# A change to a kernel

A Trainium2 kernel in Tile for eight cores. Each change is traced through the code before it is run; then its result is given, and at the end why.

## The inputs

From the reference program:

~~~python
D_MODEL = 2048
BATCH = 1
SEQ = 512
DEPTH = 1
CHUNK = 64
N_META = 16
D_RWKV = 1024
RWKV_HEAD = 64
N_RWKV_HEADS = D_RWKV // RWKV_HEAD
D_DECAY_LORA = 64
D_AAA_LORA = 64
D_CONV = 1024
CONV_GROUP = 64
CONV_WIDTH = 3
RMS_EPS = 1e-6
LNX_EPS = 64e-5
RW_COLS = 4 * D_RWKV + D_DECAY_LORA + D_AAA_LORA
CV_COLS = 4 * D_CONV
IN_COLS = RW_COLS + CV_COLS
D_MIX = D_RWKV + D_CONV
kernel_name = "hymba_rwkv7_shortconv_block"
_drawn_inputs = setup_float32
def setup_float32(seed: int = 0) -> dict:
    key = jax.random.key(0)
    ks = jax.random.split(key, 20)
    f32 = jnp.float32
    x = jax.random.normal(ks[0], (BATCH, SEQ, D_MODEL), f32)
    meta_tokens = jax.random.normal(ks[1], (N_META, D_MODEL), f32)
    norm_in_g = 1.0 + 0.05 * jax.random.normal(ks[2], (DEPTH, D_MODEL), f32)
    w_in = jax.random.normal(ks[3], (DEPTH, D_MODEL, IN_COLS), f32) * D_MODEL ** -0.5
    mu_shift = jax.random.uniform(ks[4], (DEPTH, RW_COLS), f32)
    w0 = jax.random.uniform(ks[5], (DEPTH, D_RWKV), f32, minval=-6.0, maxval=1.0)
    w_lora_up = jax.random.normal(ks[6], (DEPTH, D_DECAY_LORA, D_RWKV), f32) * D_DECAY_LORA ** -0.5
    a0 = 0.1 * jax.random.normal(ks[7], (DEPTH, D_RWKV), f32)
    a_lora_up = jax.random.normal(ks[8], (DEPTH, D_AAA_LORA, D_RWKV), f32) * D_AAA_LORA ** -0.5
    k_k = 0.85 + 0.05 * jax.random.normal(ks[9], (DEPTH, D_RWKV), f32)
    k_a = 1.0 + 0.05 * jax.random.normal(ks[10], (DEPTH, D_RWKV), f32)
    r_k = 0.1 * jax.random.normal(ks[11], (DEPTH, N_RWKV_HEADS, RWKV_HEAD), f32)
    lnx_g = 1.0 + 0.05 * jax.random.normal(ks[12], (DEPTH, D_RWKV), f32)
    lnx_b = 0.01 * jax.random.normal(ks[13], (DEPTH, D_RWKV), f32)
    conv_w = jax.random.normal(ks[14], (DEPTH, CONV_WIDTH, D_CONV), f32) * CONV_WIDTH ** -0.5
    w_out = jax.random.normal(ks[15], (DEPTH, D_MIX, D_MODEL), f32) * D_MIX ** -0.5
    norm_f_g = 1.0 + 0.05 * jax.random.normal(ks[16], (D_MODEL,), f32)
    return {"x": x, "meta_tokens": meta_tokens, "norm_in_g": norm_in_g, "w_in": w_in,
            "mu_shift": mu_shift, "w0": w0, "w_lora_up": w_lora_up, "a0": a0,
            "a_lora_up": a_lora_up, "k_k": k_k, "k_a": k_a, "r_k": r_k,
            "lnx_g": lnx_g, "lnx_b": lnx_b, "conv_w": conv_w, "w_out": w_out,
            "norm_f_g": norm_f_g}
def setup_float32(seed=0):
    import zlib
    import numpy as np
    out = dict(_drawn_inputs(seed))
    spreads = {}
    factors = {'w_lora_up': 3.754,
     'a0': 5.063,
     'k_k': 12.272,
     'k_a': 3.761,
     'lnx_g': 3.981,
     'lnx_b': 28.445}
    for name, (base, spread) in spreads.items():
        noise = np.random.default_rng([zlib.crc32(name.encode()), seed]).standard_normal(out[name].shape)
        drawn = base * np.exp(spread * noise) if base else spread * noise
        out[name] = __import__('jax').numpy.asarray(drawn.astype(out[name].dtype))
    for name, factor in factors.items():
        out[name] = (out[name] * factor).astype(out[name].dtype)
    return out
def setup_inputs():
    return {k: jnp.asarray(v).astype(jnp.bfloat16) for k, v in setup_float32(0).items()}
~~~

## The kernel

This version passes the check below. Parts that the changes do not touch are left out, as marked.

~~~python
import numpy as np
import ml_dtypes
from concourse import mybir
import concourse.bass as bass
from concourse.libnrt import PhysicalAddress, get_dma_mask_from_physical
SH = ("core_a", "core_b", "hbm")
GROUPS = [list(range(8))]
BF = mybir.dt.bfloat16
F32 = mybir.dt.float32
AF = mybir.ActivationFunctionType
ALU = mybir.AluOpType
L, NM, D = 528, 16, 2048
HL = 264
def input_shard_spec():
    return {
        "w0": (None, SH), "a0": (None, SH), "k_k": (None, SH), "k_a": (None, SH),
        "r_k": (None, SH, None), "lnx_g": (None, SH), "lnx_b": (None, SH),
        "conv_w": (None, None, SH), "w_lora_up": (None, None, SH), "a_lora_up": (None, None, SH),
        "w_out": (None, None, SH), "norm_f_g": (SH,),
    }
def _consts():
    c = {}
# ... lines 23 to 33 left out
    c["i64"] = i64; c["cen"] = cen; c["mn"] = mn; c["mb"] = mb; c["mi"] = mi
    bo = np.zeros((128, 128)); bo[:64, :64] = 1; bo[64:, 64:] = 1
    c["bones"] = bo; c["bmean"] = bo / 64
    off, cur = {}, 0
    for k, v in c.items():
        off[k] = (cur, v.shape[1]); cur += v.shape[1]
    return np.concatenate(list(c.values()), 1), off
def _select():
    s = np.zeros((8, 82, 66 + 32))
    for r in range(8):
        for t in range(66):
            s[r, t if r else (t - 16 if t >= 16 else 66 + t), t] = 1
        s[r, :32, 66:] = np.eye(32)
    return s.reshape(8 * 82, 98)
def _peer(arm, r):
    node_base = arm.logical - arm.logical % 8
    for q in range(8):
        pa = PhysicalAddress.from_phys(arm.pa.host_device_id * 8 + q, node_id=arm.node_id_4)
        if pa.to_logical() == node_base + r:
            return pa
def kernel(tc, ins, outs):
    nc = tc.nc
    V, S, P, T = nc.vector, nc.scalar, nc.gpsimd, nc.tensor
    pid = nc.partition_id()
    out = outs[0]
    x, meta, w_in = ins["x"][0], ins["meta_tokens"], ins["w_in"][0]
    cst, off = _consts()
    cdram = nc.inline_tensor(cst.astype(ml_dtypes.bfloat16), name="cst_tab")
    sdram = nc.inline_tensor(_select().astype(ml_dtypes.bfloat16), name="sel_tab")
    from contextlib import ExitStack
    with ExitStack() as es:
# ... lines 65 to 67 left out
        pr = es.enter_context(tc.psum_pool(name="pr", bufs=1))
        es.enter_context(tc.manual_schedule(engines={mybir.EngineType.PE, mybir.EngineType.Activation, mybir.EngineType.DVE}))
        def tl(name, shape, dt=BF):
            return sb.tile(shape, dt, name=name)
        def pslot(name, shape, dt=F32):
            return pp.tile(shape, dt, name=name, tag="pp")
        def pbank(name, shape, tag, dt=F32):
            return pr.tile(shape, dt, name=name, tag=tag)
        def after(late, *early):
            for e in early:
                tc.add_manual_dep(late.ins, e.ins.name, mybir.DependencyInfo(mybir.DependencyClass.NoSync, mybir.DependencyReason.DATA), reason="order")
        LNEXP, EXPTANH = "natural_log_exp_and_others", "exp_and_others"
        def table(name, prev):
            i = S.preload_act_table_set(name)
            after(i, prev)
            return i
        S.preload_act_table_set(LNEXP)
        warm = tl("warm", [128, 256])
        V.memset(warm[:], 1.0)
        pwm = pslot("pwm", [128, 2, 512])
        for i in range(30):
            T.matmul(pwm[:, i % 2, 0:256], lhsT=warm[:, 0:128], rhs=warm[:], start=True, stop=True)
        xm = tl("xm", [82, D])
        sel = tl("sel", [82, 98])
        prg = tl("prg", [16, 128])
        prow = tl("prow", [16, 128])
        ct = tl("ct", [128, cst.shape[1]])
        C = {k: ct[:, o:o + n] for k, (o, n) in off.items()}
        dma = nc.sync.dma_start
        wv = w_in.rearrange("(k p) c -> p k c", p=128)
        colbase = {"r": 0, "k": 1024, "v": 2048, "g": 3072, "Bg": 4224, "Cg": 5248, "hc": 6272, "gc": 7296}
        wt = {}
        mine = tl("mine", [128, 16, 66]); zsb = tl("zsb", [128, 66])
        wlo = tl("wlo", [128, 256]); aglo = tl("aglo", [128, 8, 256])
        def loadw(j, gate=None, parts=1):
            wt[j] = wk.tile([128, 16, 128], BF, name=f"w_{j}", tag="w", bufs=5)
            if gate is not None:
                V.tensor_copy(wt[j][0:1, 0, 0:1], gate)
            for i in range(parts):
                ks = slice(16 // parts * i, 16 // parts * (i + 1))
                dma(out=wt[j][:, ks], in_=wv[:, ks, bass.ds(pid * 128 + colbase[j], 128)])
        sdma, gdma = S.dma_start, P.dma_start
        V.memset(prow[:], 0.0)
        before = nc.s_assert_within(pid * 66 - ((pid + 7) >> 3) * 16, 0, 446, skip_runtime_bounds_check_because="66 r - 16 for r in 1..7, 0 for r = 0")
        dma(out=xm[0:66, :], in_=x[bass.ds(before, 66), :])
        sdma(out=xm[66:82, :], in_=meta[:, :])
        sdma(out=prg[:], in_=ins["norm_in_g"][0].rearrange("(k c) -> k c", c=128))
        sdma(out=prow[4:5, :], in_=ins["mu_shift"][:, 4096:4224])
        dma(out=sel[:], in_=sdram[bass.ds(pid * 82, 82), :])
        sdma(out=prow[5:6, :], in_=ins["w0"][:, :])
        loadw("k")
        loadw("v")
        dma(out=wlo[:].rearrange("p (j c) -> p j c", j=2), in_=w_in[bass.ds(pid * 256, 256), 4096:4224].rearrange("(j p) c -> p j c", p=128))
        dma(out=prow[0:4, :], in_=ins["mu_shift"][0, 0:4096].rearrange("(j c) -> j c", j=4)[:, bass.ds(pid * 128, 128)])
        gdma(out=prow[9:10, :], in_=ins["r_k"][:].rearrange("a h n -> a (h n)"))
        gdma(out=prow[10:11, :], in_=ins["lnx_g"][:, :])
        gdma(out=prow[11:12, :], in_=ins["lnx_b"][:, :])
        gdma(out=prow[12:15, :], in_=ins["conv_w"][0])
        for j, nm in enumerate(["a0", "k_k", "k_a"]):
            dma(out=prow[6 + j:7 + j, :], in_=ins[nm][:, :])
        lup = tl("lup", [128, 128])
        dma(out=lup[0:64, :], in_=ins["w_lora_up"][0])
        dma(out=lup[64:128, :], in_=ins["a_lora_up"][0])
        def late_loads():
            loadw("r", zsb[0:1, 0:1], 2)
            dma(out=ct[:], in_=cdram[:, :])
            for j in ["hc", "Cg", "g", "gc", "Bg"]:
                loadw(j)
        def last_loads():
            V.tensor_copy(wo[0:1, 0, 0:1], hc[0:1, 0:1])
            dma(out=xres[:], in_=x.rearrange("(i p) c -> p i c", p=128)[:, :, bass.ds(pid * 256, 256)])
            dma(out=gf[:], in_=ins["norm_f_g"][:].unsqueeze(0).to_broadcast([128, 256]))
            dma(out=wo[:], in_=ins["w_out"][0].rearrange("(k p) c -> p k c", p=128))
        wo = tl("wo", [128, 16, 256])
        xres = tl("xres", [128, 4, 256])
        gf = tl("gf", [128, 256])
        agh = [tl(f"agh{j}", [128, 8, 4, 66]) for j in range(4)]
        agz = tl("agz", [128, 8, 66])
        mix, ag = {}, {}
        MK = [("c", 0), ("c", 1), ("r", 0), ("r", 1)]
        for b, hf in MK:
            mix[b, hf] = tl(f"mix{b}{hf}", [128, 256])
            ag[b, hf] = tl(f"ag{b}{hf}", [128, 8, 256])
        gb = [tl(f"gb{i}", [128, 8, 258], mybir.dt.uint16) for i in range(4)]
        gbB, gbF = [t[:].bitcast(BF) for t in gb], [t[:].bitcast(F32) for t in gb]
        cc = es.enter_context(tc.collective(replica_groups=GROUPS, sems=14,
                                            shared_outs=[aglo[:]] + [t[:] for t in agh] + [agz[:]] + [ag[k][:] for k in MK] + [t[:] for t in gb]))
        sem = dict(zip(["lo", "h0", "h1", "h2", "h3", "z"] + MK + [0, 1, 2, 3], cc.sems))
        def gather(key, dst, src):
            inc = cc.remote_dma_broadcast_einops(dst, src, remote_sem=sem[key], repeat="R p f -> S p R f")
            cc.wait_inc(sem[key], inc, acquire=[dst])
        epsb = tl("epsb", [128, 3], F32)
        V.memset(epsb[:, 0:1], 1e-6)
        V.memset(epsb[:, 1:2], 64e-5)
        V.memset(epsb[:, 2:3], 12.0 * float(np.log(2.0)))
        eps_in, eps_ln, b_kk = epsb[:, 0:1], epsb[:, 1:2], epsb[:, 2:3]
        smask = tl("smask", [128, L])
        P.memset(smask[:], 1.0)
        P.memset(smask[:, 0:1], 0.0)
        P.memset(smask[:, 16:L:64], 0.0)
        ss = tl("ss", [82, 2], F32)
        junk = tl("junk", [128, 2, 1024])
        S.activation(junk[0:82, 0], xm[:, 0:1024], AF.Square, accum_out=ss[:, 0:1])
        V.scalar_tensor_tensor(junk[0:82, 1], in0=xm[:, 1024:2048], scalar=1.0, in1=xm[:, 1024:2048], op0=ALU.mult, op1=ALU.mult, accum_out=ss[:, 1:2])
        rs = tl("rs", [82, 1], F32)
        V.tensor_scalar(rs[:], ss[:, 0:1], ss[:, 1:2], D * 1e-6, op0=ALU.add, op1=ALU.add)
        S.activation(rs[:], rs[:], AF.Ln, scale=1.0 / D)
        rs_i = S.activation(rs[:], rs[:], AF.Exp, scale=-0.5)
        dh = tl("dh", [82, 66]); dl = tl("dl", [82, 66])
        V.tensor_scalar(dh[:], sel[:, 0:66], rs[:], None, op0=ALU.mult)
        V.scalar_tensor_tensor(dl[:], in0=sel[:, 0:66], scalar=rs[:], in1=dh[:], op0=ALU.mult, op1=ALU.subtract)
        psg = pbank("psg", [128, 16], "b2", BF)
        T.transpose(psg[:], prg[:], sel[0:16, 66:82])
        gin = tl("gin", [128, 16], F32)
        V.tensor_copy(gin[:], psg[:])
        for j in range(4):
            pt = pr.tile([128, 4, 66], F32, name="xp", tag=["a1", "b1", "a2", "b2"][j])
            for kk in range(4):
                k = 4 * j + kk
                T.matmul(pt[:, kk], lhsT=xm[:, 128 * k:128 * k + 128], rhs=dh[:], start=True, stop=False)
                T.matmul(pt[:, kk], lhsT=xm[:, 128 * k:128 * k + 128], rhs=dl[:], start=False, stop=True)
            if j != 1:
                V.tensor_tensor(mine[:, 4 * j:4 * j + 4], in0=pt[:], in1=gin[:, 4 * j:4 * j + 4].unsqueeze(2).to_broadcast([128, 4, 66]), op=ALU.mult)
            else:
                for kk in range(4):
                    S.activation(mine[:, 4 * j + kk], pt[:, kk], AF.Copy, scale=gin[:, 4 * j + kk:4 * j + kk + 1])
                pre1 = table(EXPTANH, rs_i)
            gather(f"h{j}", agh[j][:].rearrange("p r k t -> p r (k t)"), mine[:, 4 * j:4 * j + 4].rearrange("p k t -> p (k t)"))
            if j == 1:
                gather("lo", aglo[:], wlo[:])
        pst = pbank("pst", [128, 16], "b1", BF)
        T.transpose(pst[:], prow[:], sel[0:16, 66:82])
        pwm = pslot("pwm", [128, 2, 512])
        for i in range(30):
            T.matmul(pwm[:, i % 2, 0:256], lhsT=warm[:, 0:128], rhs=warm[:], start=True, stop=True)
        prm = tl("prm", [128, 16], F32)
        V.tensor_copy(prm[:], pst[:])
        col = lambda j: prm[:, j:j + 1]
        mu1 = tl("mu1", [128, 5], F32)
        V.tensor_scalar(mu1[:], prm[:, 0:5], -1.0, 1.0, op0=ALU.mult, op1=ALU.add)
        hw = tl("hw", [128, 4], F32)
        V.tensor_scalar(hw[:], prm[:, 5:9], 0.5, None, op0=ALU.mult)
        ka1 = tl("ka1", [128, 1], F32)
        V.tensor_scalar(ka1[:], prm[:, 8:9], -0.5, 1.0, op0=ALU.mult, op1=ALU.add)
        kkh = tl("kkh", [128, 1], F32)
        V.tensor_scalar(kkh[:], prm[:, 7:8], 0.5, None, op0=ALU.mult)
        cwh = tl("cwh", [128, 3], F32)
        V.tensor_scalar(cwh[:], prm[:, 12:15], 0.5, None, op0=ALU.mult)
        bkk = tl("bkk", [128, 128]); kk2 = tl("kk2", [128, 1], F32)
        V.tensor_tensor(kk2[:], in0=prm[:, 7:8], in1=prm[:, 7:8], op=ALU.mult)
        h2 = lambda ap: ap.rearrange("p (a b) -> p a b", a=2)
        class Fill:
            todo, ps, k, late = [], None, 0, []
        def steps(ps, j, ks):
            for k in ks:
                for a in range(2):
                    T.matmul(ps[:, a, 0:HL].rearrange("p (r t) -> p r t", r=4), lhsT=wt[j][:, k, :], rhs=agh[k // 4][:, 4 * a:4 * a + 4, k % 4, :],
                             start=k == 0, stop=k == 15)
        def fill(n):
            for _ in range(n):
                if not Fill.todo:
                    return
                j, done = Fill.todo[0]
                if j == "Bg":
                    last(done)
                    continue
                if Fill.ps is None:
                    Fill.ps, Fill.k = pslot("psp", [128, 2, 512]), 0
                steps(Fill.ps, j, [Fill.k])
                Fill.k += 1
                if Fill.k == 16:
                    ps, Fill.ps = Fill.ps[:, :, 0:HL], None
                    Fill.todo.pop(0)
                    done(ps)
# ... lines 242 to 253 left out
        def shift(j, src, mi):
            t1 = wk.tile([128, L + 2], BF, name="t1")
            V.memset(t1[:, 0:1], 0.0)
            S.activation(h2(t1[:, 1:L + 1]), src, AF.Copy, scale=col(mi))
            o = p_[j]
            V.scalar_tensor_tensor(h2(o[:]), in0=src, scalar=mu1[:, mi:mi + 1], in1=h2(t1[:, 0:L]), op0=ALU.mult, op1=ALU.add)
            return o
        pad = {j: tl(f"pad_{j}", [128, 48 + L]) for j in ("v", "al", "be", "ka", "rho")}
        for j in ("v", "al", "be", "ka"):
            P.memset(pad[j][:, 0:48], 0.0)
        p_ = {j: tl(f"p_{j}", [128, L]) for j in ("lo", "k", "r", "g")}
        p_["v"] = pad["v"][:, 48:48 + L]
        kt, v_, r_, g_, lo = p_["k"], p_["v"], p_["r"], p_["g"], p_["lo"]
        sq = tl("sq", [128, L]); rho = pad["rho"][:, 48:48 + L]; kp = tl("kp", [128, L]); rk1 = tl("rk1", [128, 512]); rr = tl("rr", [128, 512])
        tg = tl("tg", [128, 512]); sg = tl("sg", [128, 512])
        tgc = tl("tgc", [128, L]); sgc = tl("sgc", [128, L]); hc = tl("hc", [128, L]); u = tl("u", [128, L])
        marks = {}
        cc3 = [tl(f"cc{j}", [128, 512]) for j in range(3)]
        c1 = tl("c1", [128, 512]); c2 = tl("c2", [128, 512])
        def done_r(ps):
            Fill.late.append(lambda: shift("r", ps, 0))
            Fill.late.append(products)
        def products():
            V.tensor_tensor(rho[:], in0=r_[:], in1=Pb[:, 1:L + 1], op=ALU.mult)
            S.activation(rr[:], r_[:, 16:L], AF.Copy, scale=col(9))
            P.tensor_tensor(rk1[:], in0=rr[:], in1=kp[:, 16:L], op=ALU.mult)
        def done_g(ps):
            Fill.late.append(lambda: shift("g", ps, 3))
            Fill.late.append(lambda: S.activation(tg[:], g_[:, 16:L], AF.Tanh, scale=0.5))
            Fill.late.append(gate)
        def gate():
            V.tensor_scalar(tg[:], tg[:], 0.5, 0.5, op0=ALU.mult, op1=ALU.add)
            V.tensor_tensor(sg[:], in0=tg[:], in1=g_[:, 16:L], op=ALU.mult)
        def flush():
            if Fill.late:
                Fill.late.pop(0)()
        def done_gc(ps):
            marks["gc"] = S.activation(h2(tgc[:]), ps, AF.Tanh, scale=0.5)
            Fill.late.append(lambda: V.scalar_tensor_tensor(h2(sgc[:]), in0=h2(tgc[:]), scalar=1.0, in1=ps, op0=ALU.add, op1=ALU.mult))
        def done_hc(ps):
            S.activation(h2(hc[:]), ps, AF.Copy)
            last_loads()
        def done_Cg(ps):
            Fill.late.append(lambda: V.tensor_tensor(h2(u[:]), in0=h2(hc[:]), in1=ps, op=ALU.mult))
            def scaled():
                for j, c in enumerate(cc3):
                    S.activation(c[:], u[:, 14 + j:L - 2 + j], AF.Copy, scale=cwh[:, j:j + 1])
            Fill.late += [scaled, taps]
        def taps():
            V.tensor_tensor(c1[:], in0=cc3[0][:], in1=cc3[1][:], op=ALU.add)
            V.tensor_tensor(c1[:], in0=c1[:], in1=cc3[2][:], op=ALU.add)
        def done_Bg(ps, a):
            if a == 0:
                while Fill.late:
                    flush()
                V.tensor_tensor(c2[:], in0=c1[:], in1=sgc[:, 16:L], op=ALU.mult)
                V.tensor_tensor(mix["c", 0][:], in0=c2[:, 0:256], in1=ps[0][:, 16:272], op=ALU.mult)
            else:
                V.tensor_tensor(mix["c", 1][:, 0:58], in0=c2[:, 256:314], in1=ps[0][:, 272:330], op=ALU.mult)
                V.tensor_tensor(mix["c", 1][:, 58:256], in0=c2[:, 314:512], in1=ps[1][:, 0:198], op=ALU.mult)
            gather(("c", a), ag["c", a][:], mix["c", a][:])
        Fill.todo = [("r", done_r), ("hc", done_hc), ("Cg", done_Cg), ("g", done_g), ("gc", done_gc), ("Bg", done_Bg)]
        psk, psv = (pslot("psp", [128, 2, 512]) for _ in range(2))
        for j in range(2):
            steps(psk, "k", range(4 * j, 4 * j + 4))
            steps(psv, "v", range(4 * j, 4 * j + 4))
        pz = pbank("pz", [128, 66], "a1")
        for k in range(16):
            T.matmul(pz[:], lhsT=aglo[:, k // 2, 128 * (k % 2):128 * (k % 2) + 128], rhs=mine[:, k], start=k == 0, stop=k == 15)
        V.tensor_copy(zsb[:], pz[:])
        gather("z", agz[:], zsb[:])
        late_loads()
        steps(psk, "k", range(8, 16))
        agzf = agz[:].rearrange("p r t -> p (r t)")
        shift("lo", h2(agzf), 4)
        shift("k", psk[:, :, 0:HL], 1)
        tw = tl("tw", [64, L])
        after(S.activation(tw[:], lo[0:64, :], AF.Tanh), pre1)
        V.tensor_tensor(sq[:], in0=kt[:], in1=kt[:], op=ALU.mult)
        V.tensor_scalar(bkk[:], C["bones"], kk2[:], None, op0=ALU.mult)
        steps(psv, "v", range(8, 12))
        th = tl("th", [128, L], F32); tha = tl("tha", [128, L])
        lw = tl("lw", [128, L], F32); cum = tl("cum", [128, L], F32)
        Pb = tl("Pb", [128, L + 2]); Pn = tl("Pn", [128, L]); PC = tl("PC", [128, 9], F32)
        V.memset(Pb[:, 0:1], 1.0)
        kPe = tl("kPe", [128, L])
        aa = tl("aa", [128, L]); fk = tl("fk", [128, L]); kaP = tl("kaP", [128, L]); fkP = tl("fkP", [128, L])
        al, be, ka = (pad[j][:, 48:48 + L] for j in ("al", "be", "ka"))
        c5 = float(0.5 * np.exp(-0.5))
        span = ((0, 272), (272, L))
        def lora(hf):
            t0, t1 = span[hf]
            sl = slice(t0, t1)
            for rows, src, dst, bi, tag in ((slice(0, 64), tw[:], th, 0, ("a1", "a2")[hf]), (slice(64, 128), lo[64:128, :], tha, 1, ("b1", "b2")[hf])):
                ps = pbank("pup", [128, t1 - t0], tag)
                T.matmul(ps[:], lhsT=lup[rows, :], rhs=src[:, sl], start=True, stop=True)
                i = S.activation(dst[:, sl], ps[:], AF.Tanh, scale=0.5, bias=hw[:, bi:bi + 1])
            return i
        ri = tl("ri", [128, L]); kr = tl("kr", [128, L])
        n2s = tl("n2s", [128, L], F32)
        def knorm(hf):
            sl = slice(*span[hf])
            n2 = pbank("n2", [128, span[hf][1] - span[hf][0]], ("a1", "b1")[hf])
            T.matmul(n2[:], lhsT=bkk[:], rhs=sq[:, sl], start=True, stop=True)
            V.tensor_scalar(n2s[:, sl], n2[:], 1e-24, None, op0=ALU.max)
        def kunit(hf):
            sl = slice(*span[hf])
            after(S.activation(n2s[:, sl], n2s[:, sl], AF.Ln, scale=float(2.0 ** 24)), pre2)
            i = S.activation(ri[:, sl], n2s[:, sl], AF.Exp, scale=-0.5, bias=b_kk)
            V.tensor_tensor(kr[:, sl], in0=kt[:, sl], in1=ri[:, sl], op=ALU.mult)
            return i
        def decay(hf):
            sl = slice(*span[hf])
            V.tensor_scalar(lw[:, sl], th[:, sl], -c5, -c5, op0=ALU.mult, op1=ALU.add)
            V.tensor_tensor_scan(cum[:, sl], smask[:, sl], lw[:, sl], 0.0, op0=ALU.mult, op1=ALU.add)
        def powers(hf):
            t0, t1 = span[hf]
            sl = slice(t0, t1)
            S.activation(Pb[:, 1 + t0:1 + t1], cum[:, sl], AF.Exp)
            S.activation(Pn[:, sl], cum[:, sl], AF.Exp, scale=-1.0)
            cs, c0, cn = (slice(16, 272, 64), 0, 5) if hf == 0 else (slice(272, L, 64), 5, 4)
            S.activation(PC[:, c0:c0 + cn], cum[:, 15 + 64 * c0:t1:64], AF.Exp)
            V.tensor_scalar(kPe[:, sl], Pb[:, sl], col(7), None, op0=ALU.mult)
            V.tensor_copy(kPe[:, cs], col(7).to_broadcast([128, 4]))
            E = V if hf == 0 else P
            E.tensor_scalar(aa[:, sl], tha[:, sl], kkh[:], kkh[:], op0=ALU.mult, op1=ALU.add)
            E.tensor_scalar(fk[:, sl], tha[:, sl], hw[:, 3:4], ka1[:], op0=ALU.mult, op1=ALU.add)
            E.tensor_tensor(kaP[:, sl], in0=aa[:, sl], in1=Pn[:, sl], op=ALU.mult)
            E.tensor_tensor(fkP[:, sl], in0=fk[:, sl], in1=Pn[:, sl], op=ALU.mult)
        def rates(hf):
            sl = slice(*span[hf])
            V.tensor_tensor(al[:, sl], in0=kr[:, sl], in1=kPe[:, sl], op=ALU.mult)
            V.tensor_tensor(be[:, sl], in0=kr[:, sl], in1=kaP[:, sl], op=ALU.mult)
            V.tensor_tensor(ka[:, sl], in0=kt[:, sl], in1=fkP[:, sl], op=ALU.mult)
        pre2 = table(LNEXP, lora(0))
        steps(psv, "v", range(12, 14))
        knorm(0)
        knorm(1)
        steps(psv, "v", range(14, 16))
        Fill.late.append(lambda: shift("v", psv[:, :, 0:HL], 2))
        decay(0)
        powers(0)
        kunit(0)
        rates(0)
        pre4 = table(EXPTANH, kunit(1))
        fill(6)
        after(lora(1), pre4)
        fill(2)
        hs = lambda h, n: slice(64 * h, 64 * h + n)
        class Grp:
            def __init__(g, gi, t0, n, c, tags):
                g.eff = 64 if gi else 16
                g.gi, g.t0, g.n, g.c, g.tags = gi, t0, n, c, tags
                g.ci = {0: 0, 1: 1, 2: 5}[gi]
                g.steps = 3 if gi == 2 else n
                g.rows = [hs(0, c), hs(1, c)] if c < 64 else [slice(0, 128)]
            def t(g, q):
                return slice(48 + g.t0 + q * g.c, 48 + g.t0 + (q + 1) * g.c)
            def ps(g, nm, shape, w):
                return pr.tile(shape, F32, name=nm, tag=g.tags[w])
            def sbt(g, nm, shape, bufs=1):
                return wk.tile(shape, BF, name=f"{nm}_{g.gi}", bufs=bufs)
            def each(g, fn):
                for q in range(g.n):
                    for h in range(2):
                        fn(q, hs(h, g.c), hs(h, 64))
            def inverse(g):
                n, c = g.n, g.c
                pN = g.ps("pN", [128, 2, n, c], 0)
                def f(q, o, ch):
                    T.matmul(pN[o, 0, q], lhsT=pad["al"][ch, g.t(q)], rhs=pad["be"][ch, g.t(q)], start=True, stop=True)
                    T.matmul(pN[o, 1, q], lhsT=pad["be"][ch, g.t(q)], rhs=pad["al"][ch, g.t(q)], start=True, stop=True)
                g.each(f)
                PQ = g.sbt("PQ", [128, 2, n, c], 2)
# ... lines 428 to 433 left out
                def f(q, o, ch):
                    T.matmul(pb_[o, q], lhsT=pad["ka"][ch, g.t(q)], rhs=pad["al"][ch, g.t(q)], start=True, stop=True)
                    T.matmul(pk[o, q], lhsT=pad["ka"][ch, g.t(q)], rhs=C["i64"][ch, :], start=True, stop=True)
                g.each(f)
                g.B3 = g.sbt("B3", [128, n, c])
                R = g.sbt("R", [128, n, c], 2)
# ... lines 440 to 449 left out
                    def f(q, o, ch):
                        T.matmul(pn[o, 0, q], lhsT=PQ[o, 1, q], rhs=PQ[o, 0, q], start=True, stop=True)
                        if kk == 2:
                            T.matmul(pn[o, 1, q], lhsT=PQ[o, 0, q], rhs=PQ[o, 1, q], start=True, stop=True)
# ... lines 454 to 458 left out
                PQ = square(PQ, 2)
# ... lines 460 to 467 left out
                while m_ < g.eff:
# ... lines 469 to 474 left out
                    R, PQ = Rn, Pn_
# ... lines 476 to 478 left out
            def values(g):
                n, c = g.n, g.c
                tv = g.ps("tv", [128, n, 64], 1)
                g.each(lambda q, o, ch: T.matmul(tv[o, q], lhsT=pad["v"][ch, g.t(q)], rhs=C["cen"][ch, :], start=True, stop=True))
                for rw in g.rows:
                    S.activation(g.tr[rw, 3], tv[rw], AF.Copy)
                yield
                lv = g.ps("lv", [128, n, 64], 1)
                LV = g.sbt("LV", [128, n, 64])
                g.each(lambda q, o, ch: T.matmul(lv[o, q], lhsT=g.B3[o, q], rhs=g.tr[o, 3, q], start=True, stop=True))
                for rw in g.rows:
                    S.activation(LV[rw], lv[rw], AF.Copy)
                yield
                pw = g.ps("pw", [128, 2, n, 64], 0)
                def f(q, o, ch):
                    T.matmul(pw[o, 0, q], lhsT=g.R[o, q], rhs=g.tr[o, 0, q], start=True, stop=True)
                    T.matmul(pw[o, 1, q], lhsT=g.R[o, q], rhs=LV[o, q], start=True, stop=True)
                g.each(f)
                g.WU = g.sbt("WU", [128, 2, n, 64])
                for rw in g.rows:
                    V.tensor_scalar(g.WU[rw, 0], pw[rw, 0], -1.0, None, op0=ALU.mult)
                    S.activation(g.WU[rw, 1], pw[rw, 1], AF.Copy, scale=-1.0)
                yield
                if g.gi:
                    pg = g.ps("pg", [128, n, 64], 1)
                    g.each(lambda q, o, ch: T.matmul(pg[ch, q], lhsT=g.WU[o, 0, q], rhs=g.tr[o, 1, q], start=True, stop=True))
                    g.GT = g.sbt("GT", [128, n, 64])
                    V.tensor_tensor(g.GT[:], in0=pg[:], in1=C["i64"].unsqueeze(1).to_broadcast([128, n, 64]), op=ALU.add)
                g.pS = g.ps("pS", [128, n, 64], 0)
                def f(q, o, ch):
                    if q == g.steps:
                        return
                    T.matmul(g.pS[ch, q], lhsT=g.tr[o, 2, q], rhs=g.tr[o, 3, q], start=True, stop=False)
                    T.matmul(g.pS[ch, q], lhsT=g.tr[o, 1, q], rhs=g.WU[o, 1, q], start=False, stop=True)
                g.each(f)
                g.Dp = wk.tile([128, n, 64], F32, name=f"Dp_{g.gi}", bufs=1)
                V.tensor_tensor(g.Dp[:, 0:g.steps], in0=g.pS[:, 0:g.steps], in1=PC[:, g.ci:g.ci + g.steps].unsqueeze(2).to_broadcast([128, g.steps, 64]), op=ALU.mult)
                yield
# ... lines 517 to 527 left out
            def outputs(g):
                n, c = g.n, g.c
                pX = g.ps("pX", [128, 2, n, c], 1)
                def f(q, o, ch):
                    T.matmul(pX[o, 0, q], lhsT=pad["ka"][ch, g.t(q)], rhs=pad["rho"][ch, g.t(q)], start=True, stop=True)
                    T.matmul(pX[o, 1, q], lhsT=pad["be"][ch, g.t(q)], rhs=pad["rho"][ch, g.t(q)], start=True, stop=True)
                g.each(f)
                X = g.sbt("X", [128, 2, n, c])
# ... lines 536 to 538 left out
                def f(q, o, ch):
                    T.matmul(pq[ch, q], lhsT=g.WU[o, 0, q], rhs=X[o, 1, q], start=True, stop=True)
                g.each(f)
                Q = g.sbt("Q", [128, n, c])
                V.tensor_tensor(Q[:], in0=pq[:], in1=rho[:, g.t0:g.t0 + n * c].rearrange("p (a b) -> p a b", a=n), op=ALU.add)
                yield
                g.py = g.ps("py", [128, n, c], 1)
# ... lines 546 to 556 left out
        def run(g):
            yield from g.inverse()
            yield from g.values()
        def bonus():
            pbn = pbank("pbn", [128, 512], "a1")
            T.matmul(pbn[:], lhsT=C["bones"], rhs=rk1[:], start=True, stop=True)
            V.tensor_tensor(bon[:], in0=pbn[:], in1=v_[:, 16:L], op=ALU.mult)
        def norm(hf, fills):
            sl = slice(256 * hf, 256 * hf + 256)
            pv = pbank("pv", [128, 256], ("a1", "a2")[hf])
            T.matmul(pv[:], lhsT=C["bmean"], rhs=ysq[:, sl], start=True, stop=True)
            fill(fills)
            rsb = wk.tile([128, 256], BF, name="rsb")
            rst = wk.tile([128, 256], F32, name="rst")
            after(S.activation(rst[:], pv[:], AF.Ln, bias=eps_ln), marks["pre3"])
            S.activation(rsb[:], rst[:], AF.Exp, scale=-0.5)
            yn = wk.tile([128, 256], BF, name="yn")
            py = (g1, g2)[hf].py
            V.tensor_tensor(yn[:], in0=py[:].rearrange("p a b -> p (a b)"), in1=rsb[:], op=ALU.mult)
            V.scalar_tensor_tensor(yn[:], in0=yn[:], scalar=col(10), in1=bon[:, sl], op0=ALU.mult, op1=ALU.add)
            V.scalar_tensor_tensor(mix["r", hf][:], in0=yn[:], scalar=col(11), in1=sg[:, sl], op0=ALU.add, op1=ALU.mult)
            gather(("r", hf), ag["r", hf][:], mix["r", hf][:])
# ... lines 579 to 581 left out
        def stages(rnd):
            for start, gen in gens:
                if rnd >= start:
                    next(gen, None)
        for rnd in range(11):
            stages(rnd)
            if rnd == 0:
                decay(1)
                powers(1)
            flush()
            if rnd == 1:
                rates(1)
                P.tensor_tensor(kp[:], in0=kt[:], in1=fk[:], op=ALU.mult)
            fill((6, 5, 5, 6, 6, 5, 5, 5, 5, 5, 5)[rnd])
        step = lambda: states.append(None if not (g := (g1 if len(states) < 5 else g2)) else g.step(len(states) - g.ci, states[-1]))
        states.append(g0.step(0, None))
        step()
        stages(11)
# ... lines 600 to 612 left out
        next(o2)
        fill(2)
        next(o1)
        step()
        next(o2)
        flush()
        fill(2)
        step()
        bonus()
        fill(3)
        next(o2)
        marks["pre3"] = table(LNEXP, marks["gc"])
        norm(0, 3)
        flush()
        norm(1, 3)
        fill(1000)
        for i in range(4):
            P.memset(gbF[i], 0.0)
        po = [pbank(f"po{i}", [128, 256], ("a1", "b1", "a2", "b2")[i])[:] for i in range(4)]
        def oproj(b, i):
            for r in range(8):
                T.matmul(po[i], lhsT=ag[b, i // 2][:, r, 128 * (i % 2):128 * (i % 2) + 128], rhs=wo[:, r + (8 if b == "c" else 0), :],
                         start=b == "r" and r == 0, stop=b == "c" and r == 7)
        def send(i):
            hh = wk.tile([128, 256], F32, name="hh")
            V.tensor_tensor(hh[:], in0=po[i], in1=xres[:, i, :], op=ALU.add)
            V.tensor_tensor(gbB[i][:, 0, 0:256], in0=hh[:], in1=gf[:], op=ALU.mult)
            S.activation(junk[:, i % 2, 0:256], hh[:], AF.Square, scale=D ** -0.5, accum_out=gbF[i][:, 0, 128:129])
            for arm in tc.SwitchCoreId([mybir.EngineType.Pool], n=128):
                me = arm.logical % 8
                dst = _peer(arm, 0)
                if me:
                    cc.remote_dma(gb[i][:, me, :], gb[i][:, 0, :], remote_sem=sem[i], pid=dst.pnc, routing_id=dst.rid,
                                  dma_engine_mask=get_dma_mask_from_physical(arm.pa.phys, dst.phys))
                else:
                    tot = sum(bin(get_dma_mask_from_physical(_peer(arm, r).phys, dst.phys)).count("1") for r in range(1, 8))
                    cc.wait_entry_barrier(synchronizes=[gb[i][:]])
                    cc.wait_inc(sem[i], tot, acquire=[gb[i][:]])
        s8 = [tl(f"s8{i}", [128, 1], F32) for i in range(4)]
        def total(i):
            V.reduce_sum(s8[i][:], gbF[i][:, :, 128], axis=mybir.AxisListType.X)
            S.activation(s8[i][:], s8[i][:], AF.Ln, bias=eps_in)
            S.activation(s8[i][:], s8[i][:], AF.Exp, scale=-0.5)
        def finish(i):
            ot = wk.tile([128, 8, 256], BF, name="ot", bufs=4)
# ... lines 658 to 679 left out
~~~

## The check

Each version is built for the chip and then run in the instruction-level simulator with its race detector on. The run must end, and the outputs must be finite and agree with the reference within bounds. A version can fail by a data race, a semaphore race, a deadlock, NaN or inf, wrong values, a read of memory that it has not written, or a refusal by the build. The simulator fills memory that was never written with NaN and refuses most reads of bytes that still belong to an earlier tile. Tile gives a tile its slot at its first write; tiles of one tag take their slots in the order in which the code first writes them, while other ready work may be reordered; a deadlock over slots is found when the kernel is built.

## Change 1, to the kernel above

~~~diff
--- before.py
+++ after.py
@@ -39,12 +39,15 @@
         off[k] = (cur, v.shape[1]); cur += v.shape[1]
     return np.concatenate(list(c.values()), 1), off
 def _select():
-    s = np.zeros((8, 82, 66 + 32))
+    s = np.zeros((8, 83, 67 + 32))
     for r in range(8):
-        for t in range(66):
-            s[r, t if r else (t - 16 if t >= 16 else 66 + t), t] = 1
-        s[r, :32, 66:] = np.eye(32)
-    return s.reshape(8 * 82, 98)
+        for c in range(67):
+            if r:
+                s[r, c, c] = 1
+            elif c:
+                s[r, c - 17 if c >= 17 else 66 + c, c] = 1
+        s[r, :32, 67:] = np.eye(32)
+    return s.reshape(8 * 83, 99)
 def _peer(arm, r):
     node_base = arm.logical - arm.logical % 8
     for q in range(8):
@@ -87,8 +90,8 @@
         pwm = pslot("pwm", [128, 2, 512])
         for i in range(30):
             T.matmul(pwm[:, i % 2, 0:256], lhsT=warm[:, 0:128], rhs=warm[:], start=True, stop=True)
-        xm = tl("xm", [82, D])
-        sel = tl("sel", [82, 98])
+        xm = tl("xm", [83, D])
+        sel = tl("sel", [83, 99])
         prg = tl("prg", [16, 128])
         prow = tl("prow", [16, 128])
         ct = tl("ct", [128, cst.shape[1]])
@@ -97,7 +100,7 @@
         wv = w_in.rearrange("(k p) c -> p k c", p=128)
         colbase = {"r": 0, "k": 1024, "v": 2048, "g": 3072, "Bg": 4224, "Cg": 5248, "hc": 6272, "gc": 7296}
         wt = {}
-        mine = tl("mine", [128, 16, 66]); zsb = tl("zsb", [128, 66])
+        mine = tl("mine", [128, 16, 66]); zsb = tl("zsb", [128, 66]); mz = tl("mz", [128, 16, 67])
         wlo = tl("wlo", [128, 256]); aglo = tl("aglo", [128, 8, 256])
         def loadw(j, gate=None, parts=1):
             wt[j] = wk.tile([128, 16, 128], BF, name=f"w_{j}", tag="w", bufs=5)
@@ -108,33 +111,35 @@
                 dma(out=wt[j][:, ks], in_=wv[:, ks, bass.ds(pid * 128 + colbase[j], 128)])
         sdma, gdma = S.dma_start, P.dma_start
         V.memset(prow[:], 0.0)
-        before = nc.s_assert_within(pid * 66 - ((pid + 7) >> 3) * 16, 0, 446, skip_runtime_bounds_check_because="66 r - 16 for r in 1..7, 0 for r = 0")
-        dma(out=xm[0:66, :], in_=x[bass.ds(before, 66), :])
-        sdma(out=xm[66:82, :], in_=meta[:, :])
+        before = nc.s_assert_within(pid * 66 - ((pid + 7) >> 3) * 17, 0, 445, skip_runtime_bounds_check_because="66 r - 17 for r in 1..7, 0 for r = 0")
+        dma(out=xm[0:67, :], in_=x[bass.ds(before, 67), :])
+        sdma(out=xm[67:83, :], in_=meta[:, :])
         sdma(out=prg[:], in_=ins["norm_in_g"][0].rearrange("(k c) -> k c", c=128))
         sdma(out=prow[4:5, :], in_=ins["mu_shift"][:, 4096:4224])
-        dma(out=sel[:], in_=sdram[bass.ds(pid * 82, 82), :])
+        dma(out=sel[:], in_=sdram[bass.ds(pid * 83, 83), :])
+        dma(out=prow[0:4, :], in_=ins["mu_shift"][0, 0:4096].rearrange("(j c) -> j c", j=4)[:, bass.ds(pid * 128, 128)])
         sdma(out=prow[5:6, :], in_=ins["w0"][:, :])
         loadw("k")
         loadw("v")
         dma(out=wlo[:].rearrange("p (j c) -> p j c", j=2), in_=w_in[bass.ds(pid * 256, 256), 4096:4224].rearrange("(j p) c -> p j c", p=128))
-        dma(out=prow[0:4, :], in_=ins["mu_shift"][0, 0:4096].rearrange("(j c) -> j c", j=4)[:, bass.ds(pid * 128, 128)])
         gdma(out=prow[9:10, :], in_=ins["r_k"][:].rearrange("a h n -> a (h n)"))
         gdma(out=prow[10:11, :], in_=ins["lnx_g"][:, :])
         gdma(out=prow[11:12, :], in_=ins["lnx_b"][:, :])
         gdma(out=prow[12:15, :], in_=ins["conv_w"][0])
         for j, nm in enumerate(["a0", "k_k", "k_a"]):
-            dma(out=prow[6 + j:7 + j, :], in_=ins[nm][:, :])
+            gdma(out=prow[6 + j:7 + j, :], in_=ins[nm][:, :])
         lup = tl("lup", [128, 128])
         dma(out=lup[0:64, :], in_=ins["w_lora_up"][0])
         dma(out=lup[64:128, :], in_=ins["a_lora_up"][0])
         def late_loads():
             loadw("r", zsb[0:1, 0:1], 2)
+            V.tensor_copy(ct[0:1, 0:1], zsb[0:1, 0:1])
             dma(out=ct[:], in_=cdram[:, :])
-            for j in ["hc", "Cg", "g", "gc", "Bg"]:
+            for j in ["hc", "gc", "g", "Cg", "Bg"]:
                 loadw(j)
         def last_loads():
             V.tensor_copy(wo[0:1, 0, 0:1], hc[0:1, 0:1])
+            V.tensor_copy(gf[0:1, 0:1], hc[0:1, 0:1])
             dma(out=xres[:], in_=x.rearrange("(i p) c -> p i c", p=128)[:, :, bass.ds(pid * 256, 256)])
             dma(out=gf[:], in_=ins["norm_f_g"][:].unsqueeze(0).to_broadcast([128, 256]))
             dma(out=wo[:], in_=ins["w_out"][0].rearrange("(k p) c -> p k c", p=128))
@@ -165,56 +170,42 @@
         P.memset(smask[:], 1.0)
         P.memset(smask[:, 0:1], 0.0)
         P.memset(smask[:, 16:L:64], 0.0)
-        ss = tl("ss", [82, 2], F32)
+        ss = tl("ss", [83, 2], F32)
         junk = tl("junk", [128, 2, 1024])
-        S.activation(junk[0:82, 0], xm[:, 0:1024], AF.Square, accum_out=ss[:, 0:1])
-        V.scalar_tensor_tensor(junk[0:82, 1], in0=xm[:, 1024:2048], scalar=1.0, in1=xm[:, 1024:2048], op0=ALU.mult, op1=ALU.mult, accum_out=ss[:, 1:2])
-        rs = tl("rs", [82, 1], F32)
+        S.activation(junk[0:83, 0], xm[:, 0:1024], AF.Square, accum_out=ss[:, 0:1])
+        V.scalar_tensor_tensor(junk[0:83, 1], in0=xm[:, 1024:2048], scalar=1.0, in1=xm[:, 1024:2048], op0=ALU.mult, op1=ALU.mult, accum_out=ss[:, 1:2])
+        rs = tl("rs", [83, 1], F32)
         V.tensor_scalar(rs[:], ss[:, 0:1], ss[:, 1:2], D * 1e-6, op0=ALU.add, op1=ALU.add)
         S.activation(rs[:], rs[:], AF.Ln, scale=1.0 / D)
         rs_i = S.activation(rs[:], rs[:], AF.Exp, scale=-0.5)
-        dh = tl("dh", [82, 66]); dl = tl("dl", [82, 66])
-        V.tensor_scalar(dh[:], sel[:, 0:66], rs[:], None, op0=ALU.mult)
-        V.scalar_tensor_tensor(dl[:], in0=sel[:, 0:66], scalar=rs[:], in1=dh[:], op0=ALU.mult, op1=ALU.subtract)
+        dh = tl("dh", [83, 67]); dl = tl("dl", [83, 67])
+        V.tensor_scalar(dh[:], sel[:, 0:67], rs[:], None, op0=ALU.mult)
+        V.scalar_tensor_tensor(dl[:], in0=sel[:, 0:67], scalar=rs[:], in1=dh[:], op0=ALU.mult, op1=ALU.subtract)
         psg = pbank("psg", [128, 16], "b2", BF)
-        T.transpose(psg[:], prg[:], sel[0:16, 66:82])
+        T.transpose(psg[:], prg[:], sel[0:16, 67:83])
         gin = tl("gin", [128, 16], F32)
         V.tensor_copy(gin[:], psg[:])
         for j in range(4):
-            pt = pr.tile([128, 4, 66], F32, name="xp", tag=["a1", "b1", "a2", "b2"][j])
+            pt = pr.tile([128, 4, 67], F32, name="xp", tag=["a1", "b1", "a2", "b2"][j])
             for kk in range(4):
                 k = 4 * j + kk
                 T.matmul(pt[:, kk], lhsT=xm[:, 128 * k:128 * k + 128], rhs=dh[:], start=True, stop=False)
                 T.matmul(pt[:, kk], lhsT=xm[:, 128 * k:128 * k + 128], rhs=dl[:], start=False, stop=True)
             if j != 1:
-                V.tensor_tensor(mine[:, 4 * j:4 * j + 4], in0=pt[:], in1=gin[:, 4 * j:4 * j + 4].unsqueeze(2).to_broadcast([128, 4, 66]), op=ALU.mult)
+                V.tensor_tensor(mine[:, 4 * j:4 * j + 4], in0=pt[:, :, 1:67], in1=gin[:, 4 * j:4 * j + 4].unsqueeze(2).to_broadcast([128, 4, 66]), op=ALU.mult)
             else:
                 for kk in range(4):
-                    S.activation(mine[:, 4 * j + kk], pt[:, kk], AF.Copy, scale=gin[:, 4 * j + kk:4 * j + kk + 1])
+                    S.activation(mine[:, 4 * j + kk], pt[:, kk, 1:67], AF.Copy, scale=gin[:, 4 * j + kk:4 * j + kk + 1])
                 pre1 = table(EXPTANH, rs_i)
             gather(f"h{j}", agh[j][:].rearrange("p r k t -> p r (k t)"), mine[:, 4 * j:4 * j + 4].rearrange("p k t -> p (k t)"))
+            V.tensor_tensor(mz[:, 4 * j:4 * j + 4, 0], in0=pt[:, :, 0], in1=gin[:, 4 * j:4 * j + 4], op=ALU.mult)
             if j == 1:
                 gather("lo", aglo[:], wlo[:])
-        pst = pbank("pst", [128, 16], "b1", BF)
-        T.transpose(pst[:], prow[:], sel[0:16, 66:82])
+        for j in range(4):
+            V.tensor_copy(mz[:, 4 * j:4 * j + 4, 1:67], mine[:, 4 * j:4 * j + 4])
         pwm = pslot("pwm", [128, 2, 512])
         for i in range(30):
             T.matmul(pwm[:, i % 2, 0:256], lhsT=warm[:, 0:128], rhs=warm[:], start=True, stop=True)
-        prm = tl("prm", [128, 16], F32)
-        V.tensor_copy(prm[:], pst[:])
-        col = lambda j: prm[:, j:j + 1]
-        mu1 = tl("mu1", [128, 5], F32)
-        V.tensor_scalar(mu1[:], prm[:, 0:5], -1.0, 1.0, op0=ALU.mult, op1=ALU.add)
-        hw = tl("hw", [128, 4], F32)
-        V.tensor_scalar(hw[:], prm[:, 5:9], 0.5, None, op0=ALU.mult)
-        ka1 = tl("ka1", [128, 1], F32)
-        V.tensor_scalar(ka1[:], prm[:, 8:9], -0.5, 1.0, op0=ALU.mult, op1=ALU.add)
-        kkh = tl("kkh", [128, 1], F32)
-        V.tensor_scalar(kkh[:], prm[:, 7:8], 0.5, None, op0=ALU.mult)
-        cwh = tl("cwh", [128, 3], F32)
-        V.tensor_scalar(cwh[:], prm[:, 12:15], 0.5, None, op0=ALU.mult)
-        bkk = tl("bkk", [128, 128]); kk2 = tl("kk2", [128, 1], F32)
-        V.tensor_tensor(kk2[:], in0=prm[:, 7:8], in1=prm[:, 7:8], op=ALU.mult)
         h2 = lambda ap: ap.rearrange("p (a b) -> p a b", a=2)
         class Fill:
             todo, ps, k, late = [], None, 0, []
@@ -261,9 +252,9 @@
         pad = {j: tl(f"pad_{j}", [128, 48 + L]) for j in ("v", "al", "be", "ka", "rho")}
         for j in ("v", "al", "be", "ka"):
             P.memset(pad[j][:, 0:48], 0.0)
-        p_ = {j: tl(f"p_{j}", [128, L]) for j in ("lo", "k", "r", "g")}
+        p_ = {j: tl(f"p_{j}", [128, L]) for j in ("k", "r", "g")}
         p_["v"] = pad["v"][:, 48:48 + L]
-        kt, v_, r_, g_, lo = p_["k"], p_["v"], p_["r"], p_["g"], p_["lo"]
+        kt, v_, r_, g_ = p_["k"], p_["v"], p_["r"], p_["g"]
         sq = tl("sq", [128, L]); rho = pad["rho"][:, 48:48 + L]; kp = tl("kp", [128, L]); rk1 = tl("rk1", [128, 512]); rr = tl("rr", [128, 512])
         tg = tl("tg", [128, 512]); sg = tl("sg", [128, 512])
         tgc = tl("tgc", [128, L]); sgc = tl("sgc", [128, L]); hc = tl("hc", [128, L]); u = tl("u", [128, L])
@@ -279,8 +270,11 @@
             P.tensor_tensor(rk1[:], in0=rr[:], in1=kp[:, 16:L], op=ALU.mult)
         def done_g(ps):
             Fill.late.append(lambda: shift("g", ps, 3))
-            Fill.late.append(lambda: S.activation(tg[:], g_[:, 16:L], AF.Tanh, scale=0.5))
+            Fill.late.append(gate0)
             Fill.late.append(gate)
+        def gate0():
+            i = S.activation(tg[:], g_[:, 16:L], AF.Tanh, scale=0.5)
+            marks["pre3"] = table(LNEXP, i)
         def gate():
             V.tensor_scalar(tg[:], tg[:], 0.5, 0.5, op0=ALU.mult, op1=ALU.add)
             V.tensor_tensor(sg[:], in0=tg[:], in1=g_[:, 16:L], op=ALU.mult)
@@ -288,18 +282,18 @@
             if Fill.late:
                 Fill.late.pop(0)()
         def done_gc(ps):
-            marks["gc"] = S.activation(h2(tgc[:]), ps, AF.Tanh, scale=0.5)
+            pre4 = table(EXPTANH, marks["exp"])
+            after(S.activation(h2(tgc[:]), ps, AF.Tanh, scale=0.5), pre4)
             Fill.late.append(lambda: V.scalar_tensor_tensor(h2(sgc[:]), in0=h2(tgc[:]), scalar=1.0, in1=ps, op0=ALU.add, op1=ALU.mult))
         def done_hc(ps):
             S.activation(h2(hc[:]), ps, AF.Copy)
             last_loads()
         def done_Cg(ps):
             Fill.late.append(lambda: V.tensor_tensor(h2(u[:]), in0=h2(hc[:]), in1=ps, op=ALU.mult))
-            def scaled():
-                for j, c in enumerate(cc3):
-                    S.activation(c[:], u[:, 14 + j:L - 2 + j], AF.Copy, scale=cwh[:, j:j + 1])
-            Fill.late += [scaled, taps]
+            Fill.late.append(taps)
         def taps():
+            for j, c in enumerate(cc3):
+                V.tensor_scalar(c[:], u[:, 14 + j:L - 2 + j], cwh[:, j:j + 1], None, op0=ALU.mult)
             V.tensor_tensor(c1[:], in0=cc3[0][:], in1=cc3[1][:], op=ALU.add)
             V.tensor_tensor(c1[:], in0=c1[:], in1=cc3[2][:], op=ALU.add)
         def done_Bg(ps, a):
@@ -312,26 +306,44 @@
                 V.tensor_tensor(mix["c", 1][:, 0:58], in0=c2[:, 256:314], in1=ps[0][:, 272:330], op=ALU.mult)
                 V.tensor_tensor(mix["c", 1][:, 58:256], in0=c2[:, 314:512], in1=ps[1][:, 0:198], op=ALU.mult)
             gather(("c", a), ag["c", a][:], mix["c", a][:])
-        Fill.todo = [("r", done_r), ("hc", done_hc), ("Cg", done_Cg), ("g", done_g), ("gc", done_gc), ("Bg", done_Bg)]
+        Fill.todo = [("r", done_r), ("hc", done_hc), ("gc", done_gc), ("g", done_g), ("Cg", done_Cg), ("Bg", done_Bg)]
         psk, psv = (pslot("psp", [128, 2, 512]) for _ in range(2))
-        for j in range(2):
-            steps(psk, "k", range(4 * j, 4 * j + 4))
-            steps(psv, "v", range(4 * j, 4 * j + 4))
-        pz = pbank("pz", [128, 66], "a1")
+        steps(psk, "k", range(0, 4))
+        steps(psv, "v", range(0, 4))
+        pst = pbank("pst", [128, 16], "b1", BF)
+        T.transpose(pst[:], prow[:], sel[0:16, 67:83])
+        prm = tl("prm", [128, 16], F32)
+        V.tensor_copy(prm[:], pst[:])
+        col = lambda j: prm[:, j:j + 1]
+        mu1 = tl("mu1", [128, 5], F32)
+        V.tensor_scalar(mu1[:], prm[:, 0:5], -1.0, 1.0, op0=ALU.mult, op1=ALU.add)
+        hw = tl("hw", [128, 4], F32)
+        V.tensor_scalar(hw[:], prm[:, 5:9], 0.5, None, op0=ALU.mult)
+        ka1 = tl("ka1", [128, 1], F32)
+        V.tensor_scalar(ka1[:], prm[:, 8:9], -0.5, 1.0, op0=ALU.mult, op1=ALU.add)
+        kkh = tl("kkh", [128, 1], F32)
+        V.tensor_scalar(kkh[:], prm[:, 7:8], 0.5, None, op0=ALU.mult)
+        cwh = tl("cwh", [128, 3], F32)
+        V.tensor_scalar(cwh[:], prm[:, 12:15], 0.5, None, op0=ALU.mult)
+        bkk = tl("bkk", [128, 128]); kk2 = tl("kk2", [128, 1], F32)
+        V.tensor_tensor(kk2[:], in0=prm[:, 7:8], in1=prm[:, 7:8], op=ALU.mult)
+        steps(psk, "k", range(4, 8))
+        steps(psv, "v", range(4, 8))
+        pz = pbank("pz", [128, 67], "a1")
         for k in range(16):
-            T.matmul(pz[:], lhsT=aglo[:, k // 2, 128 * (k % 2):128 * (k % 2) + 128], rhs=mine[:, k], start=k == 0, stop=k == 15)
-        V.tensor_copy(zsb[:], pz[:])
+            T.matmul(pz[:], lhsT=aglo[:, k // 2, 128 * (k % 2):128 * (k % 2) + 128], rhs=mz[:, k], start=k == 0, stop=k == 15)
+        tz = tl("tz", [128, 66])
+        S.activation(tz[:], pz[:, 0:66], AF.Copy, scale=col(4))
+        V.scalar_tensor_tensor(zsb[:], in0=pz[:, 1:67], scalar=mu1[:, 4:5], in1=tz[:], op0=ALU.mult, op1=ALU.add)
+        after(S.activation(zsb[0:64, :], zsb[0:64, :], AF.Tanh), pre1)
         gather("z", agz[:], zsb[:])
         late_loads()
-        steps(psk, "k", range(8, 16))
+        for i in range(4):
+            P.tensor_copy(gbB[i][0:1, 0, 0:1], zsb[0:1, 0:1])
+            P.memset(gbF[i], 0.0)
+        V.tensor_scalar(bkk[:], C["bones"], kk2[:], None, op0=ALU.mult)
+        steps(psk, "k", range(8, 14))
         agzf = agz[:].rearrange("p r t -> p (r t)")
-        shift("lo", h2(agzf), 4)
-        shift("k", psk[:, :, 0:HL], 1)
-        tw = tl("tw", [64, L])
-        after(S.activation(tw[:], lo[0:64, :], AF.Tanh), pre1)
-        V.tensor_tensor(sq[:], in0=kt[:], in1=kt[:], op=ALU.mult)
-        V.tensor_scalar(bkk[:], C["bones"], kk2[:], None, op0=ALU.mult)
-        steps(psv, "v", range(8, 12))
         th = tl("th", [128, L], F32); tha = tl("tha", [128, L])
         lw = tl("lw", [128, L], F32); cum = tl("cum", [128, L], F32)
         Pb = tl("Pb", [128, L + 2]); Pn = tl("Pn", [128, L]); PC = tl("PC", [128, 9], F32)
@@ -344,7 +356,7 @@
         def lora(hf):
             t0, t1 = span[hf]
             sl = slice(t0, t1)
-            for rows, src, dst, bi, tag in ((slice(0, 64), tw[:], th, 0, ("a1", "a2")[hf]), (slice(64, 128), lo[64:128, :], tha, 1, ("b1", "b2")[hf])):
+            for rows, src, dst, bi, tag in ((slice(0, 64), agzf[0:64], th, 0, ("a1", "a2")[hf]), (slice(64, 128), agzf[64:128], tha, 1, ("b1", "b2")[hf])):
                 ps = pbank("pup", [128, t1 - t0], tag)
                 T.matmul(ps[:], lhsT=lup[rows, :], rhs=src[:, sl], start=True, stop=True)
                 i = S.activation(dst[:, sl], ps[:], AF.Tanh, scale=0.5, bias=hw[:, bi:bi + 1])
@@ -372,7 +384,7 @@
             S.activation(Pb[:, 1 + t0:1 + t1], cum[:, sl], AF.Exp)
             S.activation(Pn[:, sl], cum[:, sl], AF.Exp, scale=-1.0)
             cs, c0, cn = (slice(16, 272, 64), 0, 5) if hf == 0 else (slice(272, L, 64), 5, 4)
-            S.activation(PC[:, c0:c0 + cn], cum[:, 15 + 64 * c0:t1:64], AF.Exp)
+            marks["exp"] = S.activation(PC[:, c0:c0 + cn], cum[:, 15 + 64 * c0:t1:64], AF.Exp)
             V.tensor_scalar(kPe[:, sl], Pb[:, sl], col(7), None, op0=ALU.mult)
             V.tensor_copy(kPe[:, cs], col(7).to_broadcast([128, 4]))
             E = V if hf == 0 else P
@@ -385,20 +397,24 @@
             V.tensor_tensor(al[:, sl], in0=kr[:, sl], in1=kPe[:, sl], op=ALU.mult)
             V.tensor_tensor(be[:, sl], in0=kr[:, sl], in1=kaP[:, sl], op=ALU.mult)
             V.tensor_tensor(ka[:, sl], in0=kt[:, sl], in1=fkP[:, sl], op=ALU.mult)
-        pre2 = table(LNEXP, lora(0))
-        steps(psv, "v", range(12, 14))
+        lora(0)
+        i1 = lora(1)
+        steps(psk, "k", range(14, 16))
+        decay(0)
+        shift("k", psk[:, :, 0:HL], 1)
+        V.tensor_tensor(sq[:], in0=kt[:], in1=kt[:], op=ALU.mult)
+        decay(1)
+        pre2 = table(LNEXP, i1)
+        steps(psv, "v", range(8, 14))
         knorm(0)
         knorm(1)
         steps(psv, "v", range(14, 16))
         Fill.late.append(lambda: shift("v", psv[:, :, 0:HL], 2))
-        decay(0)
+        kunit(0)
         powers(0)
-        kunit(0)
         rates(0)
-        pre4 = table(EXPTANH, kunit(1))
-        fill(6)
-        after(lora(1), pre4)
-        fill(2)
+        kunit(1)
+        fill(8)
         hs = lambda h, n: slice(64 * h, 64 * h + n)
         class Grp:
             def __init__(g, gi, t0, n, c, tags):
@@ -586,7 +602,6 @@
         for rnd in range(11):
             stages(rnd)
             if rnd == 0:
-                decay(1)
                 powers(1)
             flush()
             if rnd == 1:
@@ -621,13 +636,10 @@
         bonus()
         fill(3)
         next(o2)
-        marks["pre3"] = table(LNEXP, marks["gc"])
         norm(0, 3)
         flush()
         norm(1, 3)
         fill(1000)
-        for i in range(4):
-            P.memset(gbF[i], 0.0)
         po = [pbank(f"po{i}", [128, 256], ("a1", "b1", "a2", "b2")[i])[:] for i in range(4)]
         def oproj(b, i):
             for r in range(8):
~~~

### Trace

**Step 1. The diff in order.**
- `_select`: 83 rows, 67+32 columns per core; column 0 is the preceding token.
- `xm`, `sel`, `ss`, `rs`, `dh`, `dl`: 82→83 rows, 66→67 columns. New `mz`, `tz`.
- `before` subtracts 17. The `prow[0:4]` load moves up; `a0`, `k_k`, `k_a` move to the Pool queue.
- `late_loads` gates `ct` and swaps `gc` with `Cg`. `last_loads` gates `gf`.
- `pt` becomes `[128, 4, 67]`; `mine` takes columns 1:67, `mz` all of them.
- `pst`/`prm` and derived columns move behind `steps(psv, "v", range(0, 4))`.
- `p_["lo"]` and `tw` go; mixing and tanh are done on `zsb` before the z gather.
- `gate0`, `done_gc` and `marks["exp"]` rearrange table loads. `taps` absorbs `scaled`.
- `Fill.todo` becomes r, hc, gc, g, Cg, Bg.
- The `gbF` memsets move forward with a gate. Both `lora` and `decay` halves move early.

**Step 2. Token indices.** For r=1, `before` = 66−17 = 49; for r=4, 247; for r=7, 445, and 445+67 = 512 is exactly the end of `x`. For r=0, (0+7)>>3 = 0 gives 0. With r≥1, column c selects row c, token 66r−1+c of the 528, so column 0 is the predecessor and columns 1..66 are the old 66. With r=0, column 1 selects row 67, the first meta row; column 16 selects row 82; column 17 selects row 0; column 66 selects row 49. Column 0 is all zero, which is what `V.memset(t1[:, 0:1], 0.0)` supplied. The identity sits at columns 67..98, so `sel[0:16, 67:83]` is the 16×16 identity. The table has 664 rows and the last read ends at 7·83+83 = 664.

**Step 3. Does `pt` fit and accumulate correctly?** 4·67·4 = 1072 bytes fit a 2 KiB bank. The Trainium skill's PSUM page says a starting matmul clears the written-bits of the whole bank but not data. Each `kk` pair opens and closes before the next starts, so no open sum is lost. Its readers are Vector, or for j=1 Scalar and then Vector for column 0; Tile orders two engines on one bank of one tile.

**Step 4. `mz` coverage.** `mz[:, 4*j:4*j+4, 0]` fills column 0 for k=0..15 over j=0..3; the later copies fill columns 1:67. All 16·67 elements are written before the `pz` matmuls. The column-0 multiply has one PSUM input and one SBUF input, both `[128, 4]`.

**Step 5. The moved parameters.** `prm`, `col`, `mu1`, `hw` are first used after their new place: the `tz` line is the first to call `col(4)`; `shift` calls it only when run. Rows 0–14 of `prow` still each have a DMA behind the memset, and row 15 stays zero. `pst` takes tag `b1` after xp j=1, whose readers are earlier. The transpose waits for Pool-queue DMAs that depend only on the early memset, so no cycle appears.

**Step 6. Is the shift algebra the same?** `tz` = mu·previous, `zsb` = (1−mu)·current + `tz`. The old `shift` computed this on gathered data. Tanh then covers rows 0:64, the old `tw`. `lora` reads `agzf[0:64]` and `agzf[64:128]`, matching `lup[rows, :]`. The gather follows the tanh in the code and reads `zsb`, so it carries the final bytes.

**Step 7. Activation tables.** `pre1` loads EXPTANH at j=1; the `zsb` tanh and both `lora` halves follow. `pre2` loads LNEXP after `i1`; `kunit` and `powers` follow. Does `done_gc` come after `powers(1)`? Steps filled: 8, then 14, 19, 24, 30, 36, 41, 46, 51 by round 7. The third filler ends at 48, in round 7; `powers(1)` is in round 0. So `marks["exp"]` exists and names the later half. g ends at 64, in round 10 (66), and `gate0` runs afterwards under EXPTANH, then loads LNEXP.

**Step 8. Is `marks["pre3"]` set before `norm(0, 3)`?** Lines 600 to 612 are left out. At the end of round 10 the late queue holds shift g, gate0, gate. The former version had emptied u, scaled and taps in rounds 8, 9, 10 and held the corresponding three entries. Its `norm(0, 3)` read `sg`, written by the third entry, so three pops happened before that point. The changed lines remove no `flush`, so `gate0`, second in the queue, is popped there too.

**Step 9. The fifth filler and PSUM slots.** The r filler needs a slot: `shift("k", ...)` has released `psk`. hc starts in round 1 after shift v in round 0; gc starts in round 4 after shift r in round 2. Cg ends at 80 and its slot is freed by the first late entry, u; formerly gc at that position was freed by one late entry as well. `done_Bg` empties the queue, so `taps` writes `c1` before `c2` reads it, and `sgc` was written in round 8. `last` is left out.

**Step 10. Weight slots.** Five `w` slots hold k, v, r, hc, gc. g waits for k, Cg for v, Bg for r; fills consume r first. On the sync queue `ct` precedes g, so `bkk`, which stalls Vector on `ct`, does not wait for a weight release. Only the zsb gate stands before `ct`, and zsb needs none of these.

**Step 11. Can the early `gbF` memset erase a peer's row on core 0?** A peer sends row `me` only after `oproj` has used core 0's ("r", 1) gather. On core 0 that gather needs `bon`, hence `rk1` and `kp`, computed on Pool. The memset is ready once `zsb` exists and is coded before `kp`. Local row 0 is written in `send` later, and Tile orders that write after the memset on the same tile. The memset has moved farther from the remote writes, which removes slack from nowhere. The gating copies target SBUF and stay legal for Pool.

**Step 12. Halves and space.** `decay(1)` now follows `lora(1)`, which writes `th[:, 272:528]`; `smask` is zero at 272, so restarting the scan at 0.0 is right. `lora(1)` takes `a2` and `b2` after xp j=2 and j=3. `taps` slices end at 526, 527, 528, each 512 long. SBUF growth is 2144+132 for `mz` and `tz`, less 2112 for `p_lo` and `tw`; small.

**Step 13. Weighing.** No step ends in a failure. The riskiest new access is `norm` reading `marks["pre3"]` from a queued callback; the old read of `sg[:, sl]` in `norm` establishes the necessary pops. The early write of `gb` on core 0 is second, ordered through `kp` and `rk1`. The forecast is that the version passes, with residual doubt in the unprinted lines.

Verdict before the run: it passes the check (chance of passing: 83 in 100).

### Result

The version passed the check.

## Why change 1 passed

A near version failed with a data race:

~~~text
concourse.bass_interp.WorkerRaceCondition: Worker process crashed during simulation: 1 (exit code 1)
Worker 1 raised bass_rust.RaceCondition: Multi-core race on gb0_198: prior op issued by core 0, current op issued by core 4 (detected on core 0)
WRITE(gb0_198) without proper synchronization with prior op WRITE(gb0_198) which is core 0 Pool instruction #30, but this WRITE is only synchronized with core 0 Pool instructions through #29.
Prior Instruction I-1594 :  PL Memset wait:S[Pool_88]>=14 out=[dt.float32@gb0_198_set:[[1032, 128], [1, 1032]]] mode=Const constant=0  update:S[Pool_88]++1 layer=timed_kernel
[cut]
~~~

From that version to this one:

~~~diff
--- before.py
+++ after.py
@@ -339,4 +339,7 @@
         gather("z", agz[:], zsb[:])
         late_loads()
+        for i in range(4):
+            P.tensor_copy(gbB[i][0:1, 0, 0:1], zsb[0:1, 0:1])
+            P.memset(gbF[i], 0.0)
         V.tensor_scalar(bkk[:], C["bones"], kk2[:], None, op0=ALU.mult)
         steps(psk, "k", range(8, 14))
@@ -638,7 +641,4 @@
         norm(1, 3)
         fill(1000)
-        for i in range(4):
-            P.tensor_copy(gbB[i][0:1, 0, 0:1], hc[0:1, 0:1])
-            P.memset(gbF[i], 0.0)
         po = [pbank(f"po{i}", [128, 256], ("a1", "b1", "a2", "b2")[i])[:] for i in range(4)]
         def oproj(b, i):
~~~

The tightest place is the zeroing of `gb` on core 0. Peers write row `me` of core 0's `gb[i]`, so each `P.memset(gbF[i], 0.0)` there must be known finished to every peer before it sends. `cc.wait_inc(sem[i], tot, acquire=[gb[i][:]])` orders only core 0's later accesses, so it cannot order an earlier memset against an incoming write. What remains is the data chain: core 0's `mix["r", hf]` needs `bon`, which needs `rk1` and `kp`, both Pool results; peers need that gather before `send`.

In this version the gated memsets sit after `late_loads()`, ahead of the `kp` and `rk1` operations in the code. In the near version the same pair came after `fill(1000)`, gated on `hc`. Its message shows the result: core 4's write to `gb0_198` is "only synchronized with core 0 Pool instructions through #29", and the memset is #30. Likely #29 or an earlier Pool instruction is the last one feeding core 0's gathers.

The kernel before the change had the late memsets ungated. Pool is not in `manual_schedule`, so the scheduler likely issued them early; no run shows the order. The rule, from message and code: a remote write must follow core 0's own write through something core 0 sent once that write was known finished.

On a chip. No chip run of this version is shown, and a pass in the simulator leaves that open.

The trace in hindsight. Step 11 decided it: it asked about the early `gbF` memset and closed it through `kp` and `rk1`, although step 13 ranked it second. One false statement, in step 11: "only after `oproj` has used core 0's ("r", 1) gather". `oproj` reads `ag[b, i // 2]`, so `gb[0]` and `gb[1]` depend on ("r", 0); only `gb[2]` and `gb[3]` on ("r", 1). The closing survives because `norm(0, 3)` also reads `bon`. That Pool keeps coded order was assumed; the pass is consistent with it. Steps 8 and 9 rested partly on left-out flushes and on `last`; the pass settles `marks["pre3"]` and the PSUM slots for the simulator.

To carry over. When a local initialisation of a buffer that peers write remotely is moved or gated, follow what the initialising core sends once that initialisation is known finished, and check that each peer's write depends on that; a wait on the receiver orders only its later accesses.
